# A change to a kernel

A Trainium2 kernel in raw Bass. Each change is traced through the code before it is run; then its result is given, and at the end why.

## The inputs

From the reference program:

~~~python
D_MODEL = 1024
BATCH = 1
SEQ = 256
DEPTH = 2
GRID_W = 64
CTX_LEN = 256
HEAD_DIM = 64
N_HEADS_A = 8
N_KV_A = 2
N_HEADS_B = 8
N_HEADS_C = 8
N_KV_C = 2
MIX_WIDTH = HEAD_DIM * (N_HEADS_A + N_HEADS_B + N_HEADS_C)
Q_BLOCK = 128
NB_ROWS = 8
NB_COLS = 16
WINDOW = 128
ROPE_THETA = 10000.0
EPS = 1e-6
IN_SIZES = (
    N_HEADS_A * HEAD_DIM, N_KV_A * HEAD_DIM, N_KV_A * HEAD_DIM,
    N_HEADS_B * HEAD_DIM, N_HEADS_B * HEAD_DIM, N_HEADS_B * HEAD_DIM,
    N_HEADS_C * HEAD_DIM, N_KV_C * HEAD_DIM, N_KV_C * HEAD_DIM,
    MIX_WIDTH,
)
IN_WIDTH = sum(IN_SIZES)
NSA_HEADS = 8
NSA_KV_GROUPS = 2
NSA_REP = NSA_HEADS // NSA_KV_GROUPS
CMP_LEN = 32
CMP_STRIDE = 16
CMP_HIDDEN = 128
SEL_BLOCK = 64
SEL_TOPK = 16
WINDOW_2 = 512
MOBA_HEADS = 8
MOBA_BLOCK = 256
MOBA_TOPK = 3
D_FF = 2816
NEG = -1e30
TINY = 1e-30
FORCE_BONUS = 1e4
NSA_WIDTH = NSA_HEADS * HEAD_DIM
NSA_KV_WIDTH = NSA_KV_GROUPS * HEAD_DIM
MOBA_WIDTH = MOBA_HEADS * HEAD_DIM
def setup_inputs(seed=0):
    out = dict(first_inputs(seed))
    for name, value in second_inputs(seed + 1).items():
        if name != "x":
            out[name + "_2"] = value
    return out
def setup_inputs(seed=0):
    import zlib
    import numpy as np
    out = dict(_drawn_inputs(seed))
    spreads = {}
    factors = {'q_norm_a': 8.0,
     'k_norm_a': 8.0,
     'rpb_b': 8.0,
     'sink_c': 8.0,
     'ffn1_norm_2': 8.0,
     'mix_norm_2': 8.0,
     'cmpk_pos_2': 8.0,
     'cmpv_pos_2': 12.953,
     'ffn2_norm_2': 8.0,
     'final_norm_2': 31.999}
    for name, (base, spread) in spreads.items():
        noise = np.random.default_rng([zlib.crc32(name.encode()), seed]).standard_normal(out[name].shape)
        drawn = base * np.exp(spread * noise) if base else spread * noise
        out[name] = __import__('jax').numpy.asarray(drawn.astype(out[name].dtype))
    for name, factor in factors.items():
        out[name] = (out[name] * factor).astype(out[name].dtype)
    return out
~~~

## The kernel

This version passes the check below. Parts that the changes do not touch are left out, as marked.

~~~python
from contextlib import ExitStack
from dataclasses import asdict, dataclass
import numpy as np
import concourse.bass as bass
from concourse import mybir
F32 = mybir.dt.float32
F32R = mybir.dt.float32r
ACT = mybir.ActivationFunctionType
ALU = mybir.AluOpType
AX = mybir.AxisListType
P = 128
D = 1024
KT = D // P
T = 256
TT = T // P
HD = 64
# ... lines 17 to 19 left out
GRID_W = 64
NB_ROWS, NB_COLS = 8, 16
assert T // GRID_W <= NB_ROWS
LAYERS = 2
# ... lines 24 to 26 left out
PAN = 2048
PW = 256
# ... lines 29 to 32 left out
GATE_SLOTS = (0, 2, 4, 6, 8, 10, 12, 14)
# ... lines 34 to 43 stand in the diff
@dataclass
class Stage:
    name: str
    layer: int
    panels: int = 0
    steps: int = 0
    ticks: int = 0
    units: int = 0
    groups: int = 0
    pairs: int = 0
    turns: int = 0
    norms: int = 0
    xtiles: int = 0
    merges: int = 0
    cmps: int = 0
    tiles: int = 0
    at: dict = None
COUNTED = ("panels", "steps", "ticks", "units", "groups", "pairs", "turns", "norms", "xtiles", "merges", "cmps", "tiles")
# ... lines 62 to 65 left out
def block1_stages(l):
    ctx = l == 0
    nq = 4 if ctx else 2
    def qkv(m):
        n = QKV_PANELS[m]
        of = [token_tiles(m, j, ctx) for j in pairs_of(m)]
        return Stage("qkv" + m, l, panels=n, steps=n - 2 * len(of) + sum(x // 2 for x in of), ticks=n, tiles=sum(x - 1 for x in of))
    def gate(m):
        return Stage("gate" + m, l, panels=2, steps=2, ticks=2)
    def wout(m):
        return Stage("wout" + m, l, panels=2, steps=4, ticks=4)
# ... lines 77 to 84 stand in the diff
            qkv("A"), gate("A"), turn("A"), attn("A"),
            qkv("B"), wout("A"), gate("B"), turn("B"), attn("B"),
# ... lines 87 to 105 left out
    at = dict.fromkeys(COUNTED, 0)
# ... lines 107 to 117 left out
        s.at = dict(at)
# ... lines 119 to 124 left out
ONE, TWO, START2, PER_LAYER = plan()
def tick_tables():
    of_panel, of_step = {}, {}
    for s in [*ONE.values(), *TWO.values()]:
# ... lines 129 to 137 left out
        for i in range(s.panels):
            of_panel[p + i] = t + (i + 1) * s.ticks // s.panels
        for i in range(s.steps):
# ... lines 141 to 147 stand in the diff
def split_index(n):
# ... lines 149 to 157 left out
def bcast(ap, axis, n):
    dims = [list(d) for d in ap.ap]
    return bass.AP(ap.tensor, ap.offset, dims[:axis] + [[0, n]] + dims[axis:])
# ... lines 161 to 176 left out
def late_in_two(m, l):
# ... lines 178 to 184 stand in the diff
assert START2["panels"] % 2 == 0 and PER_LAYER["panels"] % 2 == 0
assert START2["steps"] % 2 == 0 and PER_LAYER["steps"] % 2 == 0
# ... lines 187 to 197 left out
BIASES = 2 * 512
NFIRST = CONST["eps"][1]
SMALL1 = {"norm_w": (0, 8), "ada_b": (8, 32), "qn": (32, 96), "kn": (96, 160), "sink": (160, 168)}
NSMALL1 = 168
# ... lines 202 to 204 left out
NSMALLG = 16 + 2 * KT
# ... lines 206 to 212 stand in the diff
        return ctx.enter_context(nc.semaphore(name))
# ... lines 214 to 220 left out
    tok = sb("token_major", 3 * 2048)
# ... lines 222 to 224 left out
    gates = sb("gates", 2048)
    bias = sb("near_bias", BIASES + 5 * P)
    cst = sb("consts_sb", NKEPT)
    sm1 = sb("small1_sb", LAYERS * NSMALL1)
# ... lines 229 to 231 left out
    mod = sb("modulation", LAYERS * 48)
    moda = sb("modulation_scale", LAYERS * 16)
# ... lines 234 to 239 left out
    cmpw = sb("cmp_work", 256)
# ... lines 241 to 247 left out
    psum = ctx.enter_context(nc.psum_tensor("bank", [P, 8 * 512], F32))
    banks = [psum[:, i * 512:(i + 1) * 512] for i in range(8)]
# ... lines 250 to 255 left out
    tick, tile_done = sem("pe_panel_or_step_done"), sem("token_tile_projected")
# ... lines 257 to 272 left out
    rs_ready, rcol_turned, rcol_ready = sem("token_scale_ready"), sem("token_scale_turned"), sem("token_scale_columns_ready")
# ... lines 274 to 281 stand in the diff
    near_hi = sem("near_queries_keys_hi")
    half_spread = sem("inverses_turned_by_half")
    scores, negmax, exped, normed = sem("scores"), sem("negmax"), sem("exped"), sem("probs_normed")
    probT, probT_out, pv = sem("probs_turned"), sem("probs_turned_out"), sem("values_added")
    omul, uhi, usplit = sem("heads_gated"), sem("u_hi_ready"), sem("u_split_ready")
# ... lines 287 to 304 left out
    dve_chain, act_chain = sem("dve_chain"), sem("act_chain")
    stored = sem("stored")
    L = PER_LAYER
# ... lines 308 to 311 left out
        tick: (L["ticks"], 2), tile_done: (L["tiles"], 0), freed: (L["steps"], 2),
# ... lines 313 to 325 left out
        layer = None
# ... lines 327 to 336 left out
        def next(self):
            self.n += 1
            return now(self.s, self.n)
# ... lines 340 to 384 left out
    def x_of(kt, t0=0, t1=T):
# ... lines 386 to 395 left out
    def act_x(part, blk, kt, t0, t1):
# ... lines 397 to 403 stand in the diff
    class Unit:
        parts: list
# ... lines 406 to 446 left out
        steps, pairs = [], []
# ... lines 448 to 553 left out
    def turned_to(g, c, n):
# ... lines 555 to 565 stand in the diff
        return work[:, (u % 4) * 512:(u % 4) * 512 + 512]
# ... lines 567 to 600 left out
    def _(sp):
# ... lines 602 to 605 left out
        for n in range(ADA_FIRST):
            parts, signal, _ = first_panel(n)
            if n >= 4:
                sp.wait_ge(tick, PANEL_TICK[n - 4])
            w = PAN // len(parts)
            for i, part in enumerate(parts):
                sp.dma_start(part, weights[n][:, i * w:(i + 1) * w]).then_inc(signal, 16)
            if n == 1:
                sp.dma_start(raw_of(ADA_FIRST, 0, PAN), weights[ADA_FIRST]).then_inc(loaded[0], 16)
        Place.layer = None
        def freed_panel(n):
            if n in UNSPLIT:
# ... lines 618 to 626 stand in the diff
            first = layer * L["panels"]
            for i, n in enumerate(RAWS):
# ... lines 629 to 632 left out
                sp.dma_start(raw_of(m, 0, PAN), weights[first + m]).then_inc(landed(m)[0], 16)
                if m == cmp0:
                    sp.dma_start(gates[:, 1792:1792 + KT * 32], weights[first + NSA_G][:, 0:KT * 32]).then_inc(gates_in, 16)
# ... lines 636 to 647 left out
    def _(pool):
# ... lines 649 to 651 left out
        pool.wait_ge(tick, PANEL_TICK[ADA_FIRST - 1])
        pool.dma_start(cst[:, NFIRST:NKEPT], consts[:, NFIRST:NKEPT]).then_inc(consts_in, 16)
        pool.dma_start(sm2all[:, :], small2).then_inc(consts_in, 16)
        pool.dma_start(bias[:, BIASES:BIASES + 5 * P], consts[:, NKEPT:NCONST]).then_inc(window_in, 16)
        chain = Chain(pool_chain)
        Place.layer = Place.turn = None
        def near_bias(l, i):
# ... lines 659 to 668 stand in the diff
            pool.tensor_tensor(squares_a(0), squares_a(0), squares_a(j), ALU.add).then_inc(pool_chain, 1)
            pool.wait_ge(pool_chain, chain.next())
        def halves_a():
            pool.tensor_tensor(squares_a(0)[:, 0:T], squares_a(0)[:, 0:T], squares_a(0)[:, T:2 * T], ALU.add).then_inc(acca_ready, 1)
        def add_b(k, j):
            pool.wait_ge(sqb_ready, 4 * (k - 1) + j + 1)
            pool.tensor_tensor(squares_b(0), squares_b(0), squares_b(j), ALU.add).then_inc(pool_chain, 1)
            pool.wait_ge(pool_chain, chain.next())
# ... lines 677 to 685 left out
        for kt in (3, 5, 7):
# ... lines 687 to 693 left out
        for kt in range(KT):
# ... lines 695 to 708 left out
    def _(act):
        chain = Chain(act_chain)
        Place.layer = Place.turn = None
        def round_half(n, h):
            if n in UNSPLIT:
                return
            if h == 0:
                act.wait_ge(*landed(n))
                k = split_index(n)
                if k >= 2:
                    act.wait_ge(tick, now(tick, PANEL_TICK[SPLITS[k - 2]]))
            a, b = h * PAN // 2, (h + 1) * PAN // 2
            act.activation(slot_hi(n, a, b), raw_of(n, a, b), ACT.Copy).then_inc(hi_ready, 1)
# ... lines 722 to 753 left out
        def second_norm():
            st = ONE["wout" + MIX1[-1], 0]
            def latents_hi(kt):
                if kt in (3, 5, 7):
                    act.wait_ge(pool_tile, kt // 2)
# ... lines 759 to 764 stand in the diff
            root(cstat[:, 0:4], banks[6][:, 0:4])
            act.wait_ge(scale_rows, 2)
            act.activation(inva, banks[5][:, 0:T], ACT.Copy).then_inc(inva_ready, 1)
# ... lines 768 to 785 left out
        def context_hi(tiles):
            for kt in tiles:
                act.wait_ge(ctx_ready, kt + 1)
                i = 49 + kt * 2
                act.activation(act_x(ahi, 1, kt, T, 2 * T), x_normed(kt)[:, T:2 * T], ACT.Identity,
                               bias=mod[:, i:i + 1]).then_inc(ctx_hi, 1)
        def norm_hi(weight, tiles):
            for kt in tiles:
                act.activation(act_x(ahi, 2, kt, 0, T), x_of(kt), ACT.Identity,
                               scale=weight[:, kt:kt + 1]).then_inc(xhi_ready, 1)
# ... lines 796 to 798 left out
        def attention(blk, mixer, with_ctx, st):
# ... lines 800 to 806 stand in the diff
                    w = 2 * T if with_ctx else T
# ... lines 808 to 820 stand in the diff
                    act.wait_ge(probT, now(probT, g + 1))
                    if g >= 2:
                        act.wait_ge(pv, now(pv, g - 1))
                    for c, n in steps[j].copies:
                        to, turned_in = turned_to(g, c, n), turned_from(c, n)
# ... lines 826 to 829 left out
                        for b in range(n // P):
                            o = act.activation(to[:, :, :, b, :], turned_in[:, :, :, b, :], ACT.Copy)
# ... lines 832 to 842 stand in the diff
                        u = 2 * g + e
                        act.wait_ge(negmax, now(negmax, u + 1))
# ... lines 845 to 872 left out
        for l in range(LAYERS):
# ... lines 874 to 884 left out
# ... lines 885 to 890 stand in the diff
                    for j in range(st.panels):
# ... lines 892 to 897 stand in the diff
                            sec = (Q1, K1, V1)[j // 2]
                            last = token_tiles(m, j - 1, wctx) - 1
                            act.wait_ge(freed, s)
                            if m == "B" and j < 4:
                                (hi, _), per, w, scale = near_tiles(j - 1, wctx)
                                for tt in range(last + 1):
                                    act.wait_ge(*((tile_done, tiles + tt + 1) if tt < last else (tick, PANEL_TICK[n])))
# ... lines 905 to 999 left out
                def gate(m):
# ... lines 1001 to 1003 left out
                    for j in range(2):
                        n, s = st.at["panels"] + j, st.at["steps"] + j
                        part = j and late_part(m, l)
                        for kind, tt in slots[2 * j] + slots[2 * j + 1] * (j and not part):
# ... lines 1008 to 1013 stand in the diff
                            e = act.activation(gates[:, i * 512:i * 512 + w], step_banks(s)[c][:, 0:w], ACT.Silu)
# ... lines 1015 to 1032 left out
        for layer in range(LAYERS):
# ... lines 1034 to 1216 left out
    def _(dve):
        chain = Chain(dve_chain)
        Place.layer = Place.turn = None
        def split_half(n, h):
            if n in UNSPLIT:
                return
            dve.wait_ge(hi_ready, now(hi_ready, 2 * split_index(n) + h + 1))
            a, b = h * PAN // 2, (h + 1) * PAN // 2
            dve.tensor_tensor(slot_lo(n, a, b), raw_of(n, a, b),
                              slot_hi(n, a, b).bitcast(F32), ALU.subtract).then_inc(lo_ready, 1)
# ... lines 1227 to 1283 left out
        def residual_c(q, part):
            s = ONE["wout" + MIX1[-1], 0].at["steps"] + q
            for e in range(2):
# ... lines 1287 to 1289 left out
                o = dve.scalar_tensor_tensor(x, step_banks(s)[c][:, a:a + T], mod[:, 32 + kt * 2 + part:33 + kt * 2 + part], x,
                                             ALU.mult, ALU.add)
# ... lines 1292 to 1298 stand in the diff
                dve.tensor_scalar(x_normed(kt)[:, part * T:(part + 1) * T], x_of(kt, part * T, (part + 1) * T), moda[:, a:a + 1],
                                  None, ALU.mult).then_inc((xl_ready, xc_ready)[part], 1)
        def context_lo():
            for kt in range(KT):
                dve.wait_ge(ctx_hi, kt + 1)
                i = 49 + kt * 2
                dve.scalar_tensor_tensor(act_x(alo, 1, kt, T, 2 * T), x_normed(kt)[:, T:2 * T], mod[:, i:i + 1],
                                         act_x(ahi, 1, kt, T, 2 * T).bitcast(F32), ALU.add, ALU.subtract).then_inc(ctx_split, 1)
# ... lines 1307 to 1338 left out
        def pair_modulation(t):
            dve.wait_ge(pair_cols, t + 1)
            m = mod[:, 0:32].rearrange("p (s t c) -> p s t c", s=2, t=KT)[:, :, 2 * t:2 * t + 2, :]
            cols = banks[4][:, 0:32].rearrange("p (s t c) -> p s t c", s=2, t=KT)[:, :, 2 * t:2 * t + 2, :]
            add = sm1[:, SMALL1["ada_b"][0]:SMALL1["ada_b"][0] + 2 * KT].rearrange("p (s t) -> p s t", s=2)[:, :, 2 * t:2 * t + 2]
            dve.tensor_tensor(m, cols, bcast(add, 3, 2), ALU.add).then_inc(dve_chain, 1)
            dve.wait_ge(dve_chain, chain.next())
            weight = sm1[:, SMALL1["norm_w"][0] + 2 * t:SMALL1["norm_w"][0] + 2 * t + 2]
            dve.scalar_tensor_tensor(moda[:, 4 * t:4 * t + 4].rearrange("p (t c) -> p t c", c=2),
# ... lines 1348 to 1366 stand in the diff
                                     ALU.subtract).then_inc(turn_out, 1)
        def attention(blk, mixer, with_ctx, st):
            steps, pairs = attention_plan(blk, mixer, with_ctx)
# ... lines 1370 to 1376 stand in the diff
            if blk == 1 and mixer == "C":
                dve.wait_ge(sinks_negated, 1)
            for i in range(len(steps) + 6):
# ... lines 1380 to 1398 left out
                elif 0 <= j < len(steps) and steps[j].last:
# ... lines 1400 to 1411 left out
                    if steps[j].deferred:
                        m.then_inc(dve_chain, 1)
# ... lines 1414 to 1424 stand in the diff
                        u = 2 * (g0 + j) + e
# ... lines 1426 to 1429 left out
                        dve.wait_ge(dve_chain, chain.next())
# ... lines 1431 to 1573 left out
        for l in range(LAYERS):
# ... lines 1575 to 1638 left out
            def rotate(j):
# ... lines 1640 to 1643 left out
                for tt in range(4 if j == 2 else 2 if j is None else 0):
# ... lines 1645 to 1651 left out
                    if tt >= 2:
                        dve.tensor_copy(kd.rearrange("p (h e f) -> p h e f", h=2, e=2),
                                        bcast(k.rearrange("p (h f) -> p h f", h=2), 2, 2)).then_inc(dve_chain, 1)
# ... lines 1655 to 1660 stand in the diff
                    n = st.at["panels"] + j + 2
                    late = m == "A" and j == 2
                    if m == "B" and j in (1, 3):
# ... lines 1664 to 1669 stand in the diff
                        dve.wait_ge(freed, st.at["steps"] + j + 1)
                        head_norm(j, n if late else None)
                        rotate(j)
                    if m == "C" and j:
# ... lines 1674 to 1679 stand in the diff
                done = (0 if wctx else 8) + (0 if j == 0 else 4 // near_tiles(0, wctx)[1])
                for tt in range(4 // per):
                    dve.wait_ge(near_hi, done + tt + 1)
                    o = dve.scalar_tensor_tensor(lo[:, tt * per:(tt + 1) * per, 0:w], tile4(step_banks(s + tt // 2)[tt % 2][:, :], per),
# ... lines 1684 to 1689 stand in the diff
                for j in range(2):
# ... lines 1691 to 1695 left out
                        b += 1
# ... lines 1697 to 1702 stand in the diff
                if entry:
# ... lines 1704 to 1707 left out
                for q in range(4):
                    s = st.at["steps"] + q
                    if m == "C" and wctx:
# ... lines 1711 to 1717 left out
                        scaled_c(q, 0, q + 1)
# ... lines 1719 to 1724 stand in the diff
                            o = dve.scalar_tensor_tensor(x_of(kt, part * T, (part + 1) * T), step_banks(s)[e][:, part * T:(part + 1) * T],
                                                         mod[:, l * 48 + 32 + kt * 2 + part:l * 48 + 33 + kt * 2 + part],
                                                         x_of(kt, part * T, (part + 1) * T), ALU.mult, ALU.add)
                    o.then_inc(freed, 1)
                    if entry and q:
# ... lines 1730 to 1735 stand in the diff
                    entry_add(0, 1)
# ... lines 1737 to 1744 left out
            for m in MIX1:
                if m == "A":
                    qkv("A")
# ... lines 1748 to 1763 stand in the diff
            Place.layer = layer
            chain.n = DVE_START2
# ... lines 1766 to 1970 left out
        for kt in (KT - 2, KT - 1):
# ... lines 1972 to 1974 left out
    def _(pe):
        Place.layer = Place.turn = None
# ... lines 1977 to 2007 left out
        def feature_major_rest(n, bank, m, rhs, inputs=None, blocks=range(NB)):
# ... lines 2009 to 2015 left out
        def token_major(n, dst, blk, tt, width=PW, inputs=None, tiles=range(KT), fresh=True):
# ... lines 2017 to 2042 left out
        def token_half(n, half, banks_of, blk, s, done=(), near=None):
# ... lines 2044 to 2054 left out
        def ada_panel(n, bank):
            parts, signal, count = first_panel(n) if n < ADA_FIRST else ((raw_of(n, 0, PAN),), *landed(n))
            per = KT // len(parts)
            pe.wait_ge(signal, count)
            for a in range(2):
                for g in range(4):
                    kt = 4 * a + g
                    o = pe.matmul(bank[32 * g:32 * g + 32, 0:PW], csil[:, kt * 32:(kt + 1) * 32],
                                  parts[kt // per][:, kt % per * PW:(kt % per + 1) * PW],
                                  start=a == 0, stop=a == 1, skip_group_check=True)
            o.then_inc(tick, 1)
        def warming(n, bank=banks[5], source=work[:, 2048:2560]):
            for _ in range(n):
                pe.matmul(bank[:, 0:T], ones, source[:, 0:T], start=True, stop=True, skip_group_check=True)
        def to_columns(rows, dst, width=P):
            for e in range(2):
                for c in range(0, P, width):
                    o = pe.matmul(dst[c:c + width, 2 * e:2 * e + 2], rows[:, e * P + c:e * P + c + width], const("sel"),
                                  start=True, stop=True, skip_group_check=True)
            return o
# ... lines 2075 to 2085 left out
        def token_sums(bank, squares, ready, steps, done=None):
# ... lines 2087 to 2121 left out
        def attention(blk, mixer, with_ctx, st, ahead):
# ... lines 2123 to 2150 left out
            for i in range(len(steps) + 3):
                if i < len(steps):
# ... lines 2153 to 2161 left out
                    for k in range(len(units[0].parts)):
                        for a, b in ((0, 0), (0, 1), (1, 0)):
                            for e in range(2):
                                q, keys, c, w = units[e].parts[k]
                                bank = score_bank(2 * g + e, st)
                                to = bank[:, c:c + w] if w else tile4(bank, 2)[:, :, 0:keys[b].shape[2]]
                                o = pe.matmul(to, q[a], keys[b], start=k + a + b == 0, stop=a == 1, skip_group_check=True)
                                if a == 1 and k == len(units[0].parts) - 1:
                                    o.then_inc(scores, 1)
                if late and i == 1:
                    last_gate(mixer, st.layer, range(6, NB) if late_part(mixer, st.layer) else range(0, 5 if st.layer else NB))
                j = i - 2
                if blk == 2 and j == 0:
                    pe.wait_ge(turn_out, now(turn_out, TWO["turn_moba"].at["turns"] + 2 * TT))
# ... lines 2176 to 2205 left out
                if 0 <= j < len(steps):
# ... lines 2207 to 2221 left out
                    o.then_inc(pv, 1)
# ... lines 2223 to 2247 stand in the diff
            else:
# ... lines 2249 to 2252 left out
            o.then_inc(tick, 1)
        for l in range(LAYERS):
# ... lines 2255 to 2299 left out
                        near = near_tiles(j, wctx)[1:3] if m == "B" and j < 4 else None
# ... lines 2301 to 2334 left out
                tiles = {0: (0,), 1: (1,)}.get(k, ()) if m == "B" or not wctx else {1: (0, 1)}.get(k, ())
# ... lines 2336 to 2339 left out
                        feature_quarter(st.at["panels"], 0, 0, step_banks(s)[tt], tt, *near_tiles(0, wctx)[1:3])
# ... lines 2341 to 2348 left out
            def gate(m):
# ... lines 2350 to 2352 left out
                for j in range(2):
                    n, s = st.at["panels"] + j, st.at["steps"] + j
                    take(s)
                    for c in range(1 if j and late_gate(m, l) and not late_part(m, l) else 2):
# ... lines 2357 to 2361 left out
                        if not split and (c == 1 or j and late_gate(m, l)):
                            o.then_inc(tick, 1)
                        if m == "A" and wctx and j + c == 0:
                            pe.wait_ge(pads_zero, 1)
                            pe.wait_ge(consts_in, 32)
# ... lines 2367 to 2372 stand in the diff
                        for kind, tt in slots[2 * j + c]:
                            if kind == "k" and m != "B":
                                pe.wait_ge(roped, 2 * l + (1 if m == "A" else 2))
# ... lines 2376 to 2478 left out
        for layer in range(LAYERS):
# ... lines 2480 to 2687 left out
def weight_stream(a):
# ... lines 2689 to 2698 left out
        for half in range(2):
            yield columns(w[half * D // 2:(half + 1) * D // 2], c0, 2 * PW)
    hb = NH * HD
    at = {"A": (0, hb, 0), "B": (768, 1280, 1), "C": (2304, 2816, 2)}
    for l in range(LAYERS):
        w_in, w_out = a["w_in"][l], a["w_out"][l]
        gate0 = w_in.shape[1] - 3 * hb
# ... lines 2706 to 2712 left out
        def gate(m):
# ... lines 2714 to 2717 left out
                put(columns(w_out[at[m][2] * hb:(at[m][2] + 1) * hb], j * 2 * PW, 2 * PW))
# ... lines 2719 to 2741 stand in the diff
        def ffn(which):
# ... lines 2743 to 2818 left out
    row, col = t // GRID_W, t % GRID_W
# ... lines 2820 to 2822 left out
    first = np.clip(col - NB_COLS // 2, 0, GRID_W - NB_COLS)
# ... lines 2824 to 2827 left out
    s1 = np.zeros((P, LAYERS, NSMALL1), np.float32)
    s2 = np.zeros((P, LAYERS, NSMALL2), np.float32)
# ... lines 2830 to 2844 left out
def kernel(**inputs):
    import concourse.bacc as bacc
    from concourse.bass_utils import run_bass_kernel_spmd
# ... lines 2848 to 2860 stand in the diff
~~~

## The check

Each version is built for the chip and then run in the instruction-level simulator with its race detector on. The run must end, and the outputs must be finite and agree with the reference within bounds. A version can fail by a data race, a semaphore race, a deadlock, NaN or inf, wrong values, a read of memory that it has not written, or a refusal by the build. The simulator fills memory that was never written with NaN and refuses most reads of bytes that still belong to an earlier tile.

## Change 1, to the kernel above

~~~diff
--- before.py
+++ after.py
@@ -34,10 +34,15 @@
 MIX1 = ("A", "B", "C")
 ADA_PANELS = 3 * D // PW
 ADA_FIRST = 2 * D // PW
-ADA_IN = {"A": (0, ADA_FIRST, 4), "B": (1, 0, 6), "C": (1, 6, 6)}
-ADA_SLOTS = {"A": (0, 2, 4, 6), "B": (0, 2, 4, 6, 8, 10), "C": (0, 2, 4, 6, 8, 10)}
-ADA_ROW = {"A": 0, "B": 4, "C": 10}
-ADA_ROWS = 16
+MOD_TILES = [(0, 16 + i) for i in range(KT)] + [(1, 8 + i) for i in range(KT)] + [(1, i) for i in range(KT)] + [(1, 16 + i) for i in range(KT)]
+MOD_PHASES = {("B", 0): (0, 16), ("C", 0): (16, 24), ("B", 1): (24, 32)}
+MOD_AT = {("B", 0): {"near0": (0, 3), "panel1": (3, 6), "panel2": (6, 8), "near2": (8, 11), "panel3": (11, 14), "panel4": (14, 17),
+                     "panel5": (17, 20), "out0": (20, 22), "out1": (22, 24), "out2": (24, 26), "out3": (26, 28),
+                     "gate0": (28, 30), "gate1": (30, 32)},
+          ("C", 0): {"panel1": (0, 2), "turned1": (2, 4), "panel2": (4, 6), "turned2": (6, 8), "out0": (8, 10), "out1": (10, 12),
+                     "out2": (12, 14), "out3": (14, 16)},
+          ("B", 1): {"near0": (0, 1), "panel1": (1, 3), "panel2": (3, 5), "near2": (5, 8), "panel3": (8, 10), "panel4": (10, 13),
+                     "panel5": (13, 16)}}
 QKV_PANELS = {"A": 3, "B": 6, "C": 3}
 DOWN_PANELS = FT * D // PAN
 DOWN_STEP_ENDS = [(m + 1) * FT for m in range(D // PW)]
@@ -77,8 +82,7 @@
     def turn(m):
         return Stage("turn" + m, l, turns=0 if m == "B" else nq + 2)
     def attn(m):
-        ada = ADA_IN[m][2] if ctx else 0
-        return Stage("attn" + m, l, panels=ada, ticks=ada,
+        return Stage("attn" + m, l,
                      units=24 if ctx else 16, groups=12 if ctx else 8, pairs=8 if ctx else 4)
     ada = [Stage("ada", l, panels=ADA_FIRST, steps=ADA_FIRST, ticks=ADA_FIRST)] if ctx else []
     return [*ada, Stage("norm", l, norms=1, xtiles=8),
@@ -141,7 +145,7 @@
             of_step[q + i] = t + -(-(i + 1) * s.ticks // s.steps)
     return of_panel, of_step
 PANEL_TICK, STEP_TICK = tick_tables()
-ADA_SET = {s.at["panels"] + r for s in ONE.values() if s.name.startswith(("ada", "attn")) for r in range(s.panels)}
+ADA_SET = {s.at["panels"] + r for s in ONE.values() if s.name == "ada" for r in range(s.panels)}
 NSA_G = TWO["nsa_g"].at["panels"]
 PLAIN = {NSA_G, TWO["nsa_kv"].at["panels"] + 1, TWO["nsa_kv"].at["panels"] + 3}
 UNSPLIT = ADA_SET | PLAIN
@@ -178,7 +182,7 @@
     return l == 1 and not late_part(m, l)
 ENTRY = LAYERS
 RESTS = 3
-DVE_START2, DVE_LAYER = 189, 78
+DVE_START2, DVE_LAYER = 188, 78
 POOL_ENTRY = 3
 PANELS = START2["panels"] + LAYERS * PER_LAYER["panels"]
 SPARE = 2
@@ -206,7 +210,7 @@
 Q1, K1, V1 = 0, 2048, 4096
 Q2, KC2, KS2, VS2, M2 = 0, 1024, 1536, 2048, 2560
 PT0 = 0
-def program(nc, ctx, xin, smallg, small1, small2, consts, rpb, weights, out):
+def program(nc, ctx, xin, smallg, small1, small2, consts, rpb, crows, modw, weights, out):
     def sb(name, cols, dt=F32):
         return ctx.enter_context(nc.sbuf_tensor(name, [P, cols], dt))
     def sem(name):
@@ -274,8 +278,9 @@
     table_in, hid_gated = sem("silu_table_loaded"), sem("hidden_gated")
     xhi_ready, x_split = sem("x_hi_ready"), sem("x_split_ready")
     c_zero, c_silu = sem("c_zero"), sem("c_silu")
-    row_out, row_turned = sem("modulation_row_out"), sem("modulation_row_turned")
-    mod_cols, mod_ready = sem("mod_columns"), sem("mod_ready")
+    c_rows_in, c_rows_silu = sem("c_rows_in"), sem("c_rows_silu")
+    mod_in, mod_sum = [sem(f"modulation_weights_in{i}") for i in range(3)], sem("modulation_sums_done")
+    scale_ready = sem("second_scale_ready")
     hs_sum, hs_std = sem("head_squares_summed"), sem("head_std_ready")
     roped = sem("queries_keys_ready")
     turned, turn_hi, turn_out = sem("turned"), sem("turned_hi"), sem("turned_out")
@@ -397,7 +402,16 @@
         return part[:, kt * XW[blk] + t0:kt * XW[blk] + t1]
     gate_rows, windows = tok[:, 5632:6144], tok[:, M2:M2 + 1024]
     ROWS0 = 4096
-    MOD_COLS = 512 - 4 * ADA_ROWS
+    def c_rows(m):
+        return tok[:, K1:K1 + 2 * D] if m == "B" else gates[:, :]
+    def mod_weights(m, i):
+        return tok[:, i % 2 * D:(i % 2 + 1) * D] if m == "B" else bias[:, 0:D]
+    def mod_landed(m, i):
+        if m == "C":
+            return mod_in[2], 16 * (i - MOD_PHASES["C", 0][0] + 1)
+        return mod_in[i % 2], 16 * ((i if i < 16 else i - 8) // 2 + 1)
+    def mod_products(x):
+        return psum[:, (4 + 2 * (x % 2)) * 512:(6 + 2 * (x % 2)) * 512]
     U1 = 8 * 2 * T
     H2 = 8 * T
     @dataclass
@@ -555,11 +569,11 @@
         x = probsT(g).rearrange("p (e x) -> p e x", e=2)[:, :, c:c + n]
         return x.rearrange("p e (b h q) -> p h e b q", h=2, q=HD)
     def second_bank(blk, st):
-        return blk == 1 and st.layer == 1
+        return blk == 1
     def out_bank(blk, st, pair):
         return banks[7 if second_bank(blk, st) and pair % 2 else 6]
     def late_bank(m, l):
-        return banks[7 if l else 6]
+        return banks[7]
     def turn_bank(b):
         return banks[4 + b % 3]
     def probs(u):
@@ -618,9 +632,39 @@
                 sp.wait_ge(tick, now(tick, PANEL_TICK[n]))
             else:
                 sp.wait_ge(lo_ready, now(lo_ready, 2 * split_index(n) + 2))
+        def mod_load(m, i):
+            first = MOD_PHASES[m, 0][0] if i < 24 else 24
+            held = 2 if m == "B" else 1
+            if i - first >= held:
+                sp.wait_ge(mod_sum, 2 * (i - held + 1))
+            sp.dma_start(mod_weights(m, i), modw[i]).then_inc(mod_landed(m, i)[0], 16)
+        def c_rows_load(m, l):
+            if m == "B":
+                before = ONE["attnA", l]
+                sp.wait_ge(pv, before.at["groups"] + before.groups)
+            else:
+                before = ONE["attnB", l]
+                sp.wait_ge(omul, before.at["pairs"] + before.pairs)
+            row = bass.AP(crows.tensor, crows.offset, [[0, P], [1, 2 * D]])
+            sp.dma_start(c_rows(m), row).then_inc(c_rows_in, 16)
+            for i in range(2 if m == "B" else 1):
+                mod_load(m, MOD_PHASES[m, l][0] + i)
+        mod_loads = {}
+        for (m, l), counts in (("B", 0), (1, 2, 2, 2, 1, 3, 2, 1)), (("B", 1), (0, 1, 3, 1, 1)), (("C", 0), (0, 2, 3, 2)):
+            n, i = ONE["qkv" + m, l].at["panels"] + 2, MOD_PHASES[m, l][0] + (2 if m == "B" else 1)
+            for k, count in enumerate(counts):
+                mod_loads[n + k] = [(m, i + j) for j in range(count)]
+                i += count
+            assert i == MOD_PHASES[m, l][1], (m, l, i)
         for n in range(ADA_FIRST + 1, START2["panels"] + 2):
-            freed_panel(4 if n == ADA_FIRST + 1 else n - 2)
+            before = 4 if n == ADA_FIRST + 1 else n - 2
+            for m, l in MOD_PHASES:
+                if before == ONE["qkv" + m, l].at["panels"] + 2:
+                    c_rows_load(m, l)
+            freed_panel(before)
             sp.dma_start(raw_of(n, 0, PAN), weights[n]).then_inc(loaded[n % 2], 16)
+            for m, i in mod_loads.get(before, ()):
+                mod_load(m, i)
         cmp0, kv0 = TWO["cmp_kv"].at["panels"], TWO["nsa_kv"].at["panels"]
         for layer in range(LAYERS):
             Place.layer = layer
@@ -659,10 +703,10 @@
             if i >= 3:
                 pool.wait_ge(negmax, 2 * (ONE["attnB", l].at["groups"] + i - 3) + 2)
             elif i == 2:
-                pool.wait_ge(roped, 2 * l + 1)
+                pool.wait_ge(mod_sum, 2 * MOD_PHASES["B", l][1])
                 pool.memset(no_bias, 0.0).then_inc(no_bias_zero, 1)
             elif l:
-                pool.wait_ge(negmax, 2 * (ONE["attnB", l - 1].at["groups"] + 6 + i) + 2)
+                pool.wait_ge(mod_sum, 2 * MOD_PHASES["C", 0][1])
             pool.dma_start(near_buffer(i % 3), rpb[l * NPAIR * TT + i]).then_inc(bias_in[i % 3], 16)
         def add_a(k, j):
             pool.wait_ge(sqa_ready, now(sqa_ready, 4 * (k - 1) + j + 1))
@@ -759,6 +803,8 @@
                 else:
                     act.wait_ge(tile_ready, (0, 1, 2, 4, 6).index(kt) + 1)
                 i = 48 + kt * 2
+                if kt == 0:
+                    act.wait_ge(mod_sum, 2 * MOD_PHASES["C", 0][1])
                 act.activation(act_x(ahi, 1, kt, 0, T), x_normed(kt)[:, 0:T], ACT.Identity,
                                bias=mod[:, i:i + 1]).then_inc(xhi_ready, 1)
             act.wait_ge(suma_done, 1)
@@ -800,7 +846,6 @@
             steps, pairs = attention_plan(blk, mixer, with_ctx)
             g0, p0 = st.at["groups"], st.at["pairs"]
             late = late_gate(mixer, st.layer) if blk == 1 else 0
-            sooner = 0 if blk == 2 else -2 if not with_ctx else 2 if mixer == "A" else 0
             for i in range(len(steps) + 6):
                 def last_tanh():
                     act.wait_ge(gate_last, late)
@@ -808,13 +853,6 @@
                     act.activation(gates[:, 1536:1536 + w], late_bank(mixer, st.layer)[:, 0:w], ACT.Tanh, scale=0.5).then_inc(gate_tanh, 1)
                 if late and i == 2 and not late_in_two(mixer, st.layer):
                     last_tanh()
-                for r, slot in enumerate(ADA_SLOTS[mixer] if st.panels and blk == 1 else ()):
-                    n, row = st.at["panels"] + r, ADA_ROW[mixer] + r
-                    if i == slot + 1:
-                        if row:
-                            act.wait_ge(row_turned, row)
-                        act.wait_ge(tick, PANEL_TICK[n])
-                        act.activation(cmpw[:, 0:PW], banks[7][:, 0:PW], ACT.Copy).then_inc(row_out, 1)
                 j = i - 2
                 if 0 <= j < len(steps):
                     g = g0 + j
@@ -832,11 +870,8 @@
                     o.then_inc(probT_out, 1)
                 if late and i == 3 and late_in_two(mixer, st.layer):
                     last_tanh()
-                if blk == 1 and 3 <= i + sooner < 5:
-                    round_half(ONE["gate" + mixer, st.layer].at["panels"] + 3, i + sooner - 3)
-                for r, slot in enumerate(ADA_SLOTS[mixer] if st.panels and blk == 1 else ()):
-                    if 0 <= i + sooner - slot - 4 < 2:
-                        round_half(st.at["panels"] + r + 2, i + sooner - slot - 4)
+                if blk == 1 and 5 <= i < 7:
+                    round_half(ONE["gate" + mixer, st.layer].at["panels"] + 3, i - 5)
                 if i < len(steps):
                     g = g0 + i
                     for e, un in enumerate(steps[i].units):
@@ -885,6 +920,11 @@
             else:
                 second_norm()
             for m in MIX1:
+                def c_rows_activated(m):
+                    act.wait_ge(c_rows_in, 16 * (list(MOD_PHASES).index((m, l)) + 1))
+                    for v in range(2):
+                        half = c_rows(m)[:, v * D:(v + 1) * D]
+                        act.activation(half, half, ACT.Silu).then_inc(c_rows_silu, 1)
                 def qkv(m):
                     st = ONE["qkv" + m, l]
                     s, tiles = st.at["steps"] - 1, st.at["tiles"]
@@ -892,6 +932,8 @@
                         n = st.at["panels"] + j
                         if j in pairs_of(m):
                             round_panel(n + 2)
+                            if j == 0 and (m, l) in MOD_PHASES:
+                                c_rows_activated(m)
                             continue
                         s += 1
                         if j - 1 in pairs_of(m):
@@ -1008,6 +1050,8 @@
                             turns_hi(b, *((q_turned(0, tt), HD ** -0.5) if kind == "q" else (k_turned(0, m, tt),)))
                             b += 1
                         begin(s)
+                        if j == 0 and (m, l) == ("C", 0):
+                            act.wait_ge(mod_sum, 2 * MOD_PHASES["C", 0][1])
                         w = 2 * T if wctx else T
                         for c in range(1 if j and late_gate(m, l) else 2):
                             i = 2 * j + c
@@ -1292,7 +1336,7 @@
             return o
         def scaled_c(q, part, count):
             dve.wait_ge((lat_done, freed)[part], count)
-            dve.wait_ge(mod_ready, 2)
+            dve.wait_ge(scale_ready, 1)
             for e in range(2):
                 kt = 2 * q + e
                 a = 16 + kt * 2 + part
@@ -1348,19 +1392,25 @@
                                      mod[:, 16 + 4 * t:20 + 4 * t].rearrange("p (t c) -> p t c", c=2), 1.0, bcast(weight, 2, 2),
                                      ALU.add, ALU.mult).then_inc(pair_ready, 1)
             dve.wait_ge(pair_ready, t + 1)
-        def modulation(l, a, b, cols, k):
-            dve.wait_ge(mod_cols, k)
-            m = mod[:, l * 48 + 2 * a:l * 48 + 2 * b].rearrange("p (t c) -> p t c", c=2)
-            add, weight = (sm1[:, l * NSMALL1 + SMALL1[x][0]:l * NSMALL1 + SMALL1[x][1]] for x in ("ada_b", "norm_w"))
-            o = dve.tensor_tensor(m, cols.rearrange("p (t c) -> p t c", c=2), bcast(add[:, a:b], 2, 2), ALU.add)
-            if a:
-                o.then_inc(mod_ready, 1)
-                dve.wait_ge(mod_ready, k)
-                return
-            o.then_inc(dve_chain, 1)
-            dve.wait_ge(dve_chain, chain.next())
-            dve.scalar_tensor_tensor(moda[:, l * 16:(l + 1) * 16].rearrange("p (t c) -> p t c", c=2), m[:, 8:16, :], 1.0,
-                                     bcast(weight, 2, 2), ALU.add, ALU.mult).then_inc(mod_ready, 1)
+        def mod_sums(m, l, a, b):
+            for x in range(a, b):
+                i, v = MOD_PHASES[m, l][0] + x // 2, x % 2
+                layer, tile = MOD_TILES[i]
+                if x == 0:
+                    dve.wait_ge(c_rows_silu, 2 * (list(MOD_PHASES).index((m, l)) + 1))
+                dve.wait_ge(*mod_landed(m, i))
+                add = sm1[:, layer * NSMALL1 + SMALL1["ada_b"][0] + tile:layer * NSMALL1 + SMALL1["ada_b"][0] + tile + 1]
+                to = mod[:, layer * 48 + 2 * tile + v:layer * 48 + 2 * tile + v + 1]
+                if x >= 2:
+                    dve.wait_ge(mod_sum, 2 * MOD_PHASES[m, l][0] + x - 1)
+                dve.tensor_tensor_reduce(mod_products(x), mod_weights(m, i), c_rows(m)[:, v * D:(v + 1) * D], 1.0, add,
+                                         ALU.mult, ALU.add, to).then_inc(mod_sum, 1)
+        def second_scale():
+            dve.wait_ge(mod_sum, 2 * MOD_PHASES["B", 0][1])
+            weight = sm1[:, NSMALL1 + SMALL1["norm_w"][0]:NSMALL1 + SMALL1["norm_w"][1]]
+            dve.scalar_tensor_tensor(moda[:, 16:32].rearrange("p (t c) -> p t c", c=2),
+                                     mod[:, 64:80].rearrange("p (t c) -> p t c", c=2), 1.0,
+                                     bcast(weight, 2, 2), ALU.add, ALU.mult).then_inc(scale_ready, 1)
         def turns_lo(b, k, hi, lo, scale=1.0):
             dve.wait_ge(turn_hi, now(turn_hi, k + 1))
             dve.scalar_tensor_tensor(lo, tile4(turn_bank(b)[:, :], lo.shape[1]), scale, hi.bitcast(F32), ALU.mult,
@@ -1370,7 +1420,6 @@
             g0, p0 = st.at["groups"], st.at["pairs"]
             late = late_gate(mixer, st.layer) if blk == 1 else 0
             far_tail = blk == 1 and mixer == "C" and not with_ctx
-            sooner = 0 if blk == 2 else -2 if not with_ctx else 2 if mixer == "A" else 0
             if blk == 1 and mixer == "B":
                 dve.wait_ge(window_in, 16)
                 dve.wait_ge(no_bias_zero, st.layer + 1)
@@ -1414,11 +1463,8 @@
                         dve.wait_ge(dve_chain, chain.next())
                         m = dve.tensor_tensor(y, bank[:, T:2 * T], y, ALU.mult)
                     m.then_inc(omul, 1)
-                if blk == 1 and 4 <= i + sooner < 6:
-                    split_half(ONE["gate" + mixer, st.layer].at["panels"] + 3, i + sooner - 4)
-                for r, slot in enumerate(ADA_SLOTS[mixer] if st.panels and blk == 1 else ()):
-                    if 0 <= i + sooner - slot - 5 < 2:
-                        split_half(st.at["panels"] + r + 2, i + sooner - slot - 5)
+                if blk == 1 and 6 <= i < 8:
+                    split_half(ONE["gate" + mixer, st.layer].at["panels"] + 3, i - 6)
                 j = i - 1
                 if 0 <= j < len(steps) and not steps[j].deferred:
                     for e, un in enumerate(steps[j].units):
@@ -1655,6 +1701,12 @@
                         dve.wait_ge(dve_chain, chain.next())
                 if j != 0:
                     dve.sem_inc(roped if j == 2 else q_roped, 1)
+            def sums_at(m, place, tile=None):
+                a, b = MOD_AT.get((m, l), {}).get(place, (0, 0))
+                if tile is not None:
+                    a, b = (a + tile, a + tile + 1) if a + tile < b else (0, 0)
+                if b > a:
+                    mod_sums(m, l, a, b)
             def qkv(m):
                 st = ONE["qkv" + m, l]
                 for j in range(st.panels):
@@ -1664,6 +1716,7 @@
                         near_lo(j - 1)
                     if not late:
                         split_panel(n)
+                        sums_at(m, f"panel{j}")
                     if m == "A" and not wctx and j == 0:
                         context_lo()
                     if m == "A":
@@ -1674,6 +1727,7 @@
                         dve.wait_ge(freed, st.at["steps"] + st.steps - (j == 1))
                         if j == 1:
                             rotate(None)
+                        sums_at(m, f"turned{j}")
             def near_lo(j):
                 s = ONE["qkvB", l].at["steps"] + (0 if j == 0 else token_tiles("B", 0, wctx) // 2)
                 (hi, lo), per, w, scale = near_tiles(j, wctx)
@@ -1684,6 +1738,7 @@
                                                  scale, hi[:, tt * per:(tt + 1) * per, 0:w].bitcast(F32), ALU.mult, ALU.subtract)
                     if tt % 2:
                         o.then_inc(freed, 1)
+                    sums_at("B", f"near{j}", tt)
             def gate(m):
                 b = ONE["turn" + m, l].at["turns"]
                 slots = turn_slots(m, nt)
@@ -1697,6 +1752,9 @@
                     n = ONE["gate" + m, l].at["panels"] + 2
                     if j == 0 and not late_part(m, l):
                         split_panel(n)
+                    sums_at(m, f"gate{j}")
+                if (m, l) == ("B", 0):
+                    second_scale()
             def wout(m):
                 st = ONE["wout" + m, l]
                 entry = m == "C" and not wctx
@@ -1719,6 +1777,8 @@
                         scaled_c(q, 1, s + 1)
                         continue
                     begin(s)
+                    if m == "A" and q == 0:
+                        dve.wait_ge(mod_sum, 2 * (KT if wctx else MOD_PHASES["B", 1][1]))
                     for part in range(2 if wctx else 1):
                         for e in range(2):
                             kt = 2 * q + e
@@ -1730,6 +1790,8 @@
                         norm_lo(ENTRY, entry_weight, q - 1)
                     if q == 1 or q == 3 and m != "C":
                         split_panel(st.at["panels"] + q // 2 + 2)
+                    if m != "C":
+                        sums_at("BC"["AB".index(m)], f"out{q}")
                     if m == "B" and q == 2:
                         rotate(2)
                 if entry:
@@ -1748,16 +1810,12 @@
                 gate(m)
                 attention(1, m, wctx, ONE["attn" + m, l])
                 if m == "A":
-                    if wctx:
-                        modulation(0, 16, 24, banks[7][:, MOD_COLS:MOD_COLS + 16], 1)
                     qkv("B")
                     wout("A")
                 if m == "B":
                     qkv("C")
                     wout("B")
                 if m == "C":
-                    if wctx:
-                        modulation(1, 0, 24, banks[7][:, MOD_COLS + 16:MOD_COLS + 64], 2)
                     wout("C")
         assert chain.n == DVE_START2, chain.n
         for layer in range(LAYERS):
@@ -2223,25 +2281,8 @@
                 if far_tail and j == len(steps) - 2:
                     pe.wait_ge(normed, 2 * (g0 + len(steps)))
                     whole_spread(len(steps) - 1).then_inc(last_inverse, 1)
-                for r, slot in enumerate(ADA_SLOTS[mixer] if st.panels and blk == 1 else ()):
-                    row = ADA_ROW[mixer] + r
-                    if i == slot + 2:
-                        pe.wait_ge(row_out, row + 1)
-                        c = MOD_COLS + 4 * row
-                        to_columns(cmpw[:, 0:PW], banks[7][:, c:c + 4], HD).then_inc(row_turned, 1)
                 if blk == 1 and i >= len(steps):
                     ahead(i - len(steps))
-                for r, slot in enumerate(ADA_SLOTS[mixer] if st.panels and blk == 1 else ()):
-                    row = ADA_ROW[mixer] + r
-                    if i == slot:
-                        if row:
-                            pe.wait_ge(row_out, row)
-                        if row == ADA_ROW["B"]:
-                            pe.wait_ge(mod_ready, 1)
-                        ada_panel(st.at["panels"] + r, banks[7])
-            if st.panels and blk == 1 and mixer != "B":
-                pe.wait_ge(row_turned, ADA_ROW[mixer] + st.panels)
-                pe.sem_inc(mod_cols, 1)
         def branch_gate(st, r):
             if r:
                 pe.wait_ge(merge_scaled, now(merge_scaled, r))
@@ -2367,6 +2408,8 @@
                         if slots[2 * j + c] and b == ONE["turn" + m, l].at["turns"]:
                             if m != "B":
                                 pe.wait_ge(q_roped, 2 * l + (1 if m == "A" else 2))
+                            if (m, l) == ("C", 0):
+                                pe.wait_ge(mod_sum, 2 * MOD_PHASES["C", 0][1])
                             pe.wait_ge(freed, now(freed, ONE["qkv" + m, l].at["steps"] + ONE["qkv" + m, l].steps))
                             if ONE["attn" + m, l].at["pairs"] >= 1:
                                 pe.wait_ge(omul, now(omul, ONE["attn" + m, l].at["pairs"]))
@@ -2719,23 +2762,17 @@
         def ada(layer, first, count):
             for j in range(first, first + count):
                 put(columns(a["ada_w"][layer], j * PW))
-        def ada_next(m):
-            if l == 0:
-                ada(*ADA_IN[m])
         if l == 0:
             for j in range(ADA_FIRST):
                 ada(0, j // 2 + ADA_FIRST // 2 * (j % 2), 1)
         qkv("A")
         gate("A")
-        ada_next("A")
         qkv("B")
         wout("A")
         gate("B")
-        ada_next("B")
         qkv("C")
         wout("B")
         gate("C")
-        ada_next("C")
         wout("C")
     for l in range(LAYERS):
         w_in = a["w_in_2"][l]
@@ -2848,13 +2885,14 @@
     a = {k: np.asarray(v) for k, v in inputs.items()}
     both = np.concatenate([a["x"][0].T.reshape(KT, P, T), a["ctx"][0].T.reshape(KT, P, T)], 2)
     s1, s2, sg = small_tiles(a)
-    arrays = {"xin": both.transpose(1, 0, 2).reshape(P, -1), "small1": s1, "small2": s2, "smallg": sg,
+    modw = np.stack([a["ada_w"][l][:, t * P:(t + 1) * P].T for l, t in MOD_TILES])
+    arrays = {"crows": np.stack([a["c"][0], a["c_ctx"]]).reshape(1, 2 * D), "modw": modw, "xin": both.transpose(1, 0, 2).reshape(P, -1), "small1": s1, "small2": s2, "smallg": sg,
               "consts": constants(), "rpb": bias_tiles(a["rpb_b"]), "weights": weight_stream(a)}
     arrays = {k: np.ascontiguousarray(v, dtype=np.float32) for k, v in arrays.items()}
     nc = bacc.Bacc("TRN2", target_bir_lowering=False, num_devices=1, dynamic_dma_scratch_size=4096)
     t = {k: nc.dram_tensor(k, v.shape, F32, kind="ExternalInput").ap() for k, v in arrays.items()}
     out = nc.dram_tensor("out", (D, T), F32, kind="ExternalOutput").ap()
     with ExitStack() as ctx:
-        program(nc, ctx, t["xin"], t["smallg"], t["small1"], t["small2"], t["consts"], t["rpb"], t["weights"], out)
+        program(nc, ctx, t["xin"], t["smallg"], t["small1"], t["small2"], t["consts"], t["rpb"], t["crows"], t["modw"], t["weights"], out)
     r = run_bass_kernel_spmd(nc, [arrays], core_ids=[0])
     return np.ascontiguousarray(r.results[0]["out"].T).reshape(1, T, D)
~~~

### Trace

1. The diff, hunk by hunk.
- Constants: the `ADA_*` attention tables go; `MOD_TILES` (32), `MOD_PHASES` and `MOD_AT` arrive.
- `attn` stages lose panels and ticks; `ADA_SET` shrinks; `DVE_START2` goes 189→188.
- `program` gains `crows` and `modw`; semaphores `c_rows_in`, `c_rows_silu`, `mod_in[3]`, `mod_sum`, `scale_ready` replace the row ones.
- `c_rows`, `mod_weights` and `mod_products` place data in `tok`, `gates`, `bias` and banks 4-5/6-7.
- `second_bank` is true for all of block 1; `late_bank` is always bank 7.
- SP: `c_rows_load`, `mod_load`. Pool: two `near_bias` waits become `mod_sum` waits.
- ACT: silu of the rows, `mod_sum` waits, `round_half` at i=5,6. DVE: `mod_sums`, `second_scale`, `split_half` at i=6,7.
- PE: in-attention ada panels removed, one `mod_sum` wait added. Host: ada panels leave the stream, `modw` and `crows` are built.

2. Arithmetic of the replacement. `modw[i]` is a [128 outputs, 1024 inputs] tile; `tensor_tensor_reduce` multiplies it by a row broadcast over 128 partitions and adds along the free dimension from the `ada_b` column. The target is `layer*48 + 2*tile + v`, with v=0 for c and v=1 for c_ctx, matching readers `mod[:, 32+kt*2+part]` and `mod[:, 48+kt*2]`. `second_scale` reads `mod[:, 64:80]`, which is layer 1 tiles 8-15. The values are right.

3. Operand legality. Both tensor inputs are in SBUF starting at partition 0, so the quadrant issue does not arise. The product output is fp32 in PSUM, which the Trainium skill's PSUM page allows VectorE to write in 4-byte dtypes. It covers two banks; the one-bank limit stated there is for matmul output. `[[0, P], [1, 2*D]]` is a repeated DRAM source, which a DMA may have.

4. Chain count. The removed `modulation(1, 0, 24, ...)` used one `chain.next()`; `modulation(0, 16, ...)` returned before it. The new sums use `mod_sum`, `second_scale` uses `scale_ready`. 189-1=188 agrees with the assert.

5. Landing counts. B tiles alternate between `mod_in[0]` and `[1]`. i=0 waits 16, i=2 waits 32, i=14 waits 128; i=24 waits 16*(16//2+1)=144, the ninth load. Load i=2 waits `mod_sum` 2, so two DMAs never share one semaphore in flight. C: i=16 waits 16, i=23 waits 128; each load waits the previous tile's two sums. These counts are exact.

6. Can SP and DVE lock in B, layer 0? With f the first qkvB panel, tiles 0,1 come at before=f+2. Loads at f+2..f+9 are {2},{3,4},{5,6},{7,8},{9},{10,11,12},{13,14},{15}.
- First: j=0 splits f+2; near0 does x=0..2 from tiles 0,1; tile 2 waits sum 2. panel1, x=3..5, needs tile 2.
- Middle: near2 (8..10) needs tile 5, released after the split of f+4 at j=2. panel4 (14..16) needs tile 8, whose load waits sum 14, made by panel3. out0 (20,21) needs tile 10, sent after f+7 is split at j=5; tile 12 waits sum 22, made there.
- Last: out3 needs tile 13, after f+8 split at q=1. gate1 needs tile 15, after f+9 split at q=3; it waits sum 28.
Each weight DMA stands before the `mod_loads` entries of its own iteration, so f+8 and f+9 are already in. No cycle.

7. C, layer 0: loads {},{17,18},{19,20,21},{22,23}. turned1 needs 17 after the split of f+3; turned2 needs 19 after f+4; out2 needs 22 after q=1 splits f+5; 23 waits sum 46, made by out2. B, layer 1: {},{26},{27,28,29},{30},{31}. near2 uses 26,27 after j=2; panel4 needs 30, which waits sum 58 made by panel3; panel5 needs 31, which waits 60. Totals are 32, 48, 64. near0 of layer 0 needs three sub-tiles and near2 of layer 1 three; `near_hi` counting 8 in layer 0 fits 4+4. The body of `near_tiles` is left out.

8. SBUF reuse. B rows go to tok[2048:4096] and weights to tok[0:2048] only after the last `pv` of attention A. C rows go to `gates` and weights to bias[0:1024] after the last `omul` of attention B. Afterwards `act.wait_ge(mod_sum, 48)` guards the write of `gates`; Pool waits 48 before layer 1 biases 0,1, and 32 or 64 before the third buffer and `no_bias`. In-place silu waits `c_rows_in` 16, 32, 48, and the sums wait `c_rows_silu` 2, 4, 6. Closed.

9. Readers of `mod`. wout A in layer 0 waits 16 with 20 already issued; in layer 1 it waits 64, reached at panel5. ACT waits 48 before the second norm; `context_lo` follows through `ctx_hi`; `scaled_c` waits `scale_ready`. Covered.

10. Banks 4-7 before the sums. The last `pv` of A implies its turn banks were copied out, and DVE's own reads of the out banks precede. In C the row load follows all `omul`. Between sums, `x-1` orders x with x-2. After C, PE waits 48 before its first turn. After layer 1's B, `freed` from wout A follows the wait for 64.

11. Banks after the sums of B, layer 0. `second_scale` waits `mod_sum` 32, the whole phase, so anything after `normed` is ordered. Question: does `last_gate` at i=1, which may write bank 7, follow sum x=31? Scores 0 and 1 show no DVE wait, and Pool's wait reaches only DVE through `no_bias_zero`. Whether `late_gate("B", 0)` is nonzero, and what `last_gate` waits on, are left out; no unordered pair is shown.

12. `late_bank` 7 against odd pairs in layer 0: the late tanh is issued at i=2 and pair 1 cannot start before a later step; layer 1 already had bank 7 for both. The waits before `pv` are left out.

13. Moved halves: ACT at i=5,6 and DVE at i=6,7 precede `ahead` at i≥8, and the slot's previous panel ticks in `gate`, before the attention loop. Layer 1 already had this timing. No stall.

14. Weighing. Counts, loads and values close in all three phases. The riskiest access is the product write to banks 6-7 beside PE's late gate and turns; for C `pe.wait_ge(mod_sum, 2 * MOD_PHASES["C", 0][1])` closes it, for B only `second_scale` is visible. If it failed, a race on bank 7 would be the likeliest form. The forecast is that it passes.

Verdict before the run: it passes the check (chance of passing: 66 in 100).

### Result

The version failed with a data race.

~~~text
PsumBankConflict: PSUM bank conflict (core 0): PE WRITE(bank) and the earlier DVE WRITE(bank) both use PSUM bank 7, partitions 0-31, and nothing orders them: the earlier instruction is DVE instruction #279 and engine PE is only synchronized with DVE instructions through #270.
Prior Instruction I-3767 : DVE TENSOR_TENSOR_REDUCE wait:S[modulation_sums_done]>=28 out=[dt.float32@bank_set+3072:[[4096, 128], [1, 1024]], dt.float32@modulation_set+77:[[96, 128], [1, 1]]] in=[dt.float32@token_major_set:[[6144, 128], [1, 1024]], dt.float32@token_major_set+3072:[[6144, 128], [1, 1024]], dt.float32@small1_sb_set+190:[[336, 128], [1, 1]], 1] isa_opcode=174 verify=True op_name=TENSOR_TENSOR_REDUCE rd1_en=True subdim=0 shape=CustomDveShape.TTSS imm2=0.0 row=1 perf_max=0 stateful=False 
Current Instruction I-8687 :  PE Matmult wait:S[panel_lo_ready]>=29 out=[dt.float32@bank_set+3584:[[4096, 128], [1, 512]]] in=[dt.float32r@acts_set:[[15360, 128], [1, 512]], dt.float32r@panels_hi_set+128:[[4096, 128], [1, 128]]] start_tensor_calc=True stop_tensor_calc=False tile_size=(128, 128) tile_position=(0, 0) 
~~~

## Trying a fix

Step 11 raised this pair: DVE #279, waiting for 28, is sum x=29 in `gate0`; PE's matmul, waiting for 29 on `panel_lo_ready`, is likely B's `last_gate` in bank 7. PE knows DVE only through #270. The repair must order PE behind all 32 sums, x=31 included, before `last_gate`.

~~~diff
--- before.py
+++ after.py
@@ -2228,4 +2228,6 @@
                                     o.then_inc(scores, 1)
                 if late and i == 1:
+                    if (mixer, st.layer) == ("B", 0):
+                        pe.wait_ge(mod_sum, 2 * MOD_PHASES["B", 0][1])
                     last_gate(mixer, st.layer, range(6, NB) if late_part(mixer, st.layer) else range(0, 5 if st.layer else NB))
                 j = i - 2
~~~

Count 32 covers the products in both bank pairs before PE writes bank 7. The sums finish before DVE's attention work, and scores 0 and 1 are already issued, so no cycle is visible; tile 15 needs only `mod_sum` 28 and its panel split. Phase C has its PE wait, and layer 1's B phase precedes `freed` of wout A. The remaining risk is a later fault in left-out lines, such as layer 0's new use of bank 7 for odd pairs. Chance of passing: 77 in 100.

The patched version passed the check.

The pass confirms that PE lacked order behind the layer-0 B sums, and the message of the first run is gone; the patched version was not run on a chip. The patch cures the fault: count 32 is the smallest that covers x=31, the last product in banks 6-7. That the matmul is `last_gate` rested on left-out lines, as "likely" said.

## Why change 1 failed

The deciding rule is the message's: accesses by two engines to one PSUM bank within one 32-partition quadrant must be ordered. An operand-ready wait orders PE behind the split that it counts, not behind what DVE does after it. DVE makes that split at q=3 of wout A, before the sums of `gate0` and `gate1`.

Before the change no sum wrote PSUM, and layer 0's late gate used bank 6. The Trainium skill's PSUM page says that the chip does not arbitrate: an overlap raises `PSUM_COLLISION` and may drop the DVE write. A late product write could also overwrite gate results. Chip harm is possible by timing, not run.

The trace in hindsight. Step 11 asked exactly the right question, whether `last_gate` at i=1 follows sum x=31, then dropped it because "no unordered pair is shown". Step 14 admitted that for B "only `second_scale` is visible", yet forecast a pass. `second_scale` makes DVE wait for its own sums; it holds nothing on PE.

The printed code pointed the other way. `late_bank` became `banks[7]`, and the only added PE wait on `mod_sum` is under `(m, l) == ("C", 0)`. The arm `else NB` in the `last_gate` call suggests that late gates run in layer 0.

Step 12 weighed bank 7 only between the late gate and the odd pairs, and the pass of the patched version bears it out. Its comparison with layer 1 does not extend to the sums: layer 1's B sums end at `panel5`, whereas layer 0's run into `gate1`. Step 10 treated the banks before and between the sums and after the other phases, but left the exit from B, layer 0 to step 11. The load and count steps 5 to 7 recount correctly.

To carry over. When scratch products are placed in PSUM banks, find for the last product in each bank the wait on the next engine to read or write that bank. An operand-ready signal issued before those products does not order them.
